# A change to a kernel

A Trainium2 kernel in raw Bass. Each change is traced through the code before it is run; then its result is given, and at the end why.

## The inputs

From the reference program:

~~~python
D_MODEL = 1024
BATCH = 1
SEQ = 512
DEPTH = 1
GRID_W = 64
CTX_LEN = 256
D_FF = 2816
MACARON_WEIGHT = 0.5
S5_WIDTH = 512
S5_GROUP = 16
S5_GROUPS = S5_WIDTH // S5_GROUP
S5_STATE = 64
GLA_HEADS = 4
GLA_DK = 64
GLA_DV = 128
GLA_KEY = GLA_HEADS * GLA_DK
GLA_VAL = GLA_HEADS * GLA_DV
GLA_GATE_RANK = 16
GLA_GATE_NORM = 16.0
GLA_CHUNK = 64
N_DIR = 2
N_BRANCH = 2
N_MOD = 9
RMS_EPS = 1e-6
D_IN = S5_WIDTH + 2 * GLA_KEY + 2 * GLA_VAL + N_DIR * GLA_GATE_RANK + N_BRANCH * D_MODEL
kernel_name = 'hybrid_s5_gla_macaron_dit_layer'
f32 = jnp.float32
~~~

The reference program's inputs, by name, type and shape:

~~~text
x: float32 [1, 512, 1024]
c: float32 [1, 1024]
ctx: float32 [1, 256, 1024]
c_ctx: float32 [1024]
ada_w: float32 [1, 1024, 9216]
ada_b: float32 [1, 9216]
ffn1_norm: float32 [1, 1024]
ffn1_w_gate: float32 [1, 1024, 2816]
ffn1_w_up: float32 [1, 1024, 2816]
ffn1_w_down: float32 [1, 2816, 1024]
mix_norm: float32 [1, 1024]
w_in: float32 [1, 1024, 4128]
s5_lambda_re: float32 [1, 2, 32, 64]
s5_lambda_im: float32 [1, 2, 32, 64]
s5_log_dt: float32 [1, 2, 32]
s5_b_re: float32 [1, 2, 32, 64, 16]
s5_b_im: float32 [1, 2, 32, 64, 16]
s5_c_re: float32 [1, 2, 32, 16, 64]
s5_c_im: float32 [1, 2, 32, 16, 64]
s5_d: float32 [1, 512]
s5_glu_w: float32 [1, 512, 512]
s5_glu_b: float32 [1, 512]
s5_out: float32 [1, 512, 1024]
gla_gate_up: float32 [1, 2, 16, 256]
gla_gate_b: float32 [1, 2, 256]
gla_norm: float32 [1, 512]
gla_out: float32 [1, 512, 1024]
w_o: float32 [1, 1024, 1024]
ffn2_norm: float32 [1, 1024]
ffn2_w_gate: float32 [1, 1024, 2816]
ffn2_w_up: float32 [1, 1024, 2816]
ffn2_w_down: float32 [1, 2816, 1024]
final_norm: float32 [1024]
~~~

## The kernel

This version passes the check below. Parts that the changes do not touch are left out, as marked.

~~~python
from contextlib import ExitStack
import math
import numpy as np
import concourse.bass as bass
from concourse import mybir
F32 = mybir.dt.float32
F32R = mybir.dt.float32r
I32 = mybir.dt.int32
ALU = mybir.AluOpType
ACT = mybir.ActivationFunctionType
AX = mybir.AxisListType
P = 128
D = 1024
KD = D // P
FF = 2816
NL, NC = 512, 256
# ... lines 17 to 20 left out
NDIR = 2
DG = NDIR * G
# ... lines 23 to 40 left out
class Seg:
    def __init__(self, jobs, tiles, side, late=False):
        self.jobs, self.step = jobs, 2 if side else 1
        self.down0 = 2 * tiles * self.step
        self.count = self.down0 + (2 * KD if late else KD)
# ... lines 46 to 53 left out
class Part:
    def __init__(self, reps, tiles, side, late, segs, units, jobs):
# ... lines 56 to 60 left out
        self.jseg = Seg(0, tiles, side, late).count
# ... lines 62 to 86 left out
ADA_RING0, ADA_RING = 6, 2
# ... lines 88 to 96 left out
FOLD_ROWS = P // FOLD_BLOCKS
def fold_width(g):
    return D if ada_vecs(g) == 2 else D // 2
def folds_made(g):
# ... lines 101 to 106 stand in the diff
    return ADA_START if nth == 0 else None if nth == 1 else ADA_START + nth - 1
UNIT, JOB = {}, {}
def _number(table, parts):
    n = 0
    for name, count in parts:
        table[name] = n
        n += count
    table["end"] = n
_number(UNIT, [("ffn1", FFN_UNITS - 2), ("q0", 1), ("q1", 1), ("glr", 1), ("k", 2), ("v", 4), ("u", 4), ("r", 4),
               ("gb", 8), ("ga", 8), ("mb", 4), ("glu", 2), ("ma", 4), ("wo", 8), ("ffn2", FFN_UNITS)])
GLA_ORDER = [("ket", 0, 1), ("sc", 0, 1), ("u", 1, 1), ("kv", 0, 2), ("u", 2, 1), ("z", 2, 1),
             ("ket", 1, 1), ("sc", 1, 1), ("u", 3, 1), ("kv", 1, 2), ("z", 3, 1), ("u", 4, 1), ("r", 0, 1), ("out", 1, 4),
             ("ket", 2, 1), ("sc", 2, 1), ("u", 5, 1), ("kv", 2, 2), ("r", 1, 1),
             ("ket", 3, 1), ("sc", 3, 1), ("u", 6, 1), ("kv", 3, 2), ("u", 7, 1), ("r", 2, 1), ("out", 3, 4)]
GLA_JOBS = sum(count for _, _, count in GLA_ORDER)
# ... lines 122 to 128 stand in the diff
              ("norm3", 1), ("out", 4)])
NADA = 9 * KD
STAGES = [("group", 0), ("group", 1)]
for _m in range(1, PAIRS - 1):
# ... lines 133 to 161 left out
def _gla_jobs():
    n = JOB["gla"]
    for name, p, count in GLA_ORDER:
        GJ[(name, p)] = n
        n += count
# ... lines 167 to 182 left out
def last_user(n):
    for name, count, jobs in (("k", 2, JOB["k"]), ("q0", 1, JOB["q0"]), ("glr", 1, JOB["glr"]), ("q1", 1, JOB["q1"]), ("v", 4, JOB["v"]),
                              ("ga", 8, JOB["ga"]), ("wo", 4, JOB["wo"])):
        if UNIT[name] <= n < UNIT[name] + count:
# ... lines 187 to 213 left out
def build(nc, a, out):
    b_scr = nc.dram_tensor("b_scr", [DG, P, P], F32).ap()
    c_scr = nc.dram_tensor("c_scr", [P, DG, 9, GC], F32).ap()
# ... lines 217 to 222 left out
    def place(name, shape, dt, at=None):
        size = int(np.prod(shape[1:])) * 4
        off = top[0] if at is None else at
        t = nc.alloc_sbuf_tensor_at(name, shape, dt, offset=off)
        if at is None:
            top[0] += (size + 63) // 64 * 64
        assert off + size <= nc.sbuf_usable_end, (name, off + size)
        return t
    KB = 1024
# ... lines 232 to 241 left out
    ident = place("ident", [P, P], F32)
    ones = place("ones", [P, P], F32)
    vt = place("vt", [P, P], F32)
    mod = place("mod", [P, NADA, 2], F32)
# ... lines 246 to 251 stand in the diff
    nsgn = place("nsgn", [P, 1], F32)
    lam8 = place("lam8", [P, 2, DG], F32)
    gn_in = place("gn_in", [4, P], F32)
    gn = place("gn", [P, 4], F32)
# ... lines 256 to 265 left out
    fold_sb = place("fold_sb", [P, D], F32, at=fold_at)
# ... lines 267 to 269 left out
    ada_at = (nc.sbuf_usable_end - 4 * (ADA_RING + 2) * D) // 64 * 64
    ada_w = place("ada_w", [P, ADA_RING, D], F32, at=ada_at)
    ada_acc = place("ada_acc", [P, 2, D], F32, at=ada_at + 4 * ADA_RING * D)
    vecs = place("vecs", [P, P], F32, at=ada_at + 4 * ADA_RING * D)
# ... lines 274 to 297 left out
    lam_t = mix("lam_t", [P, 16, DG])
# ... lines 299 to 301 left out
    kz = place("kz", [P, NL], F32, at=x_at + 2 * KB)
    qz = [place("qz0", [P, 2, NL], F32, at=x_at + 4 * KB), place("qz1", [P, 2, NL], F32, at=ut_at + 8 * KB)]
    ke = place("ke", [P, NT], F32, at=x_at + 8 * KB)
    ket = place("ket", [P, 6, P], F32, at=x_at + 11 * KB)
    at_sb = place("at_sb", [P, 2, 2, 4, P], F32, at=x_at + 14 * KB)
    s_cur = place("s_cur", [P, 2, 2, DV], F32, at=x_at + 22 * KB)
    s_st = place("s_st", [P, 2, 8, DV], F32, at=ut_at)
    g_a = [place("g_a0", [P, NT], F32, at=stream_at), place("g_a1", [P, NT], F32, at=stream_at + 12 * KB)]
    g_b = place("g_b", [P, NT], F32, at=stream_at + 3 * KB)
    g_c = place("g_c", [P, NT], F32, at=stream_at + 6 * KB)
    g_d = place("g_d", [P, NT], F32, at=stream_at + 9 * KB)
    v_t = place("v_t", [P, 4, NT], F32, at=ut_at)
    gate_buf = place("gate_buf", [P, 2, NL], F32, at=v_at + 8 * KB)
    stream2 = [place(f"stream2_{b}", [P, 3, 4, P], F32, at=o)
               for b, o in enumerate((stream_at, stream_at + 6 * KB, glr_at))]
    lam_s = place("lam_s", [P, 2, SUP, DG], F32, at=glr_at)
    xs = place("xs", [P, NCH, DG], F32, at=xs_at)
# ... lines 319 to 323 left out
    y_hi = place("y_hi", [P, 4, NL], F32R, at=xs_at + 8 * KB)
    y_lo = place("y_lo", [P, 4, NL], F32R, at=xs_at + 16 * KB)
# ... lines 326 to 328 left out
    mb = place("mb", [P, KD, NL], F32, at=h_at + 16 * KB)
    yb_hi = place("yb_hi", [P, 4, NL], F32R, at=h_at + 32 * KB)
    yb_lo = place("yb_lo", [P, 4, NL], F32R, at=h_at + 40 * KB)
    gate_a = place("gate_a", [P, KD, NL], F32, at=scratch_at)
    m_hi = place("m_hi", [P, KD, NL], F32R, at=scratch_at)
    m_lo = place("m_lo", [P, KD, NL], F32R, at=v_at + 8 * KB)
    x_in = place("x_in", [P, 6, D], F32, at=h_at)
    ada_w0 = place("ada_w0", [P, ADA_RING0, D], F32, at=h_at + 24 * KB)
    ada_hi = place("ada_hi", [P, ADA_EARLY, D], F32, at=w_hi_at)
    ada_lo = place("ada_lo", [P, ADA_EARLY, D], F32, at=w_lo_at)
# ... lines 339 to 345 stand in the diff
            return (ada_hi, ada_lo)[k // ADA_EARLY][:, k % ADA_EARLY, :]
        return ada_w0[:, k, :] if k < ADA_RING0 else ada_last[:, k - ADA_RING0, :]
    s5p = [s5_at]
    def prep(name, shape):
        t = place(name, shape, F32, at=s5p[0])
        s5p[0] += (int(np.prod(shape[1:])) * 4 + 63) // 64 * 64
        assert s5p[0] <= ada_at, name
# ... lines 353 to 358 left out
    powers = prep("powers", [P, 2, 9, DG])
    pr, pis = powers[:, 0, :, :], powers[:, 1, :, :]
    pw = prep("pw", [P, 2, 9, 4])
    coef = prep("coef", [P, 2, DG])
# ... lines 363 to 371 left out
    s5t = place("s5t", [P, 16, DG], F32, at=s5t_at)
    lam_in = place("lam_in", [DG, 2, P], F32, at=s5t_at + 4 * KB)
    out_sb = place("out_sb", [P, 4, D], F32, at=h_at)
    xg = place("xg", [P, KD, NL], F32, at=h_at + 16 * KB)
    st_at = s5_at + 2 * NT * 4
    tx_hi = place("tx_hi", [P, 2, HK, HT], F32R, at=st_at)
    tx_lo = place("tx_lo", [P, 2, HK, HT], F32R, at=st_at + 8 * KB)
    part_sb = place("part_sb", [P, 2, 3, HT], F32, at=st_at + 16 * KB)
    assert st_at + 22 * KB <= ada_at
    wsum = place("wsum", [P, 2, 2, HK * P], F32, at=ada_at)
# ... lines 382 to 396 left out
    def lat(j):
        return ps[:, 2 * (j % 4), :]
    def ctx_(j):
        return ps[:, 2 * (j % 4) + 1, :]
# ... lines 401 to 415 left out
    def lam_p(c):
        return ps[:, 2 * c + 1, :].rearrange("p (k g) -> p k g", g=DG)
    def scan_part(c, shape):
        return ps[:, 5 + 2 * c, 0:int(np.prod(shape))].rearrange("p (k g) -> p k g", g=DG)
# ... lines 420 to 423 left out
    def both(j, n):
        return ps[:, 2 * (j % 4):2 * (j % 4) + 2, 0:n]
    def ada_cols(j, c0=0):
        return lat(j)[:, c0:c0 + 2 * KD].rearrange("p (t v) -> p t v", v=2)
# ... lines 428 to 455 left out
    with ExitStack() as es:
        def sem(name):
            return es.enter_context(nc.semaphore(name))
        job_done = sem("job_done")
        slot_read = [sem(f"slot_read{s}") for s in range(4)]
        w_here = [sem(f"w_here{s}") for s in range(4)]
        w_split = sem("w_split")
        hi_made = sem("hi_made")
        ada_here0 = [[sem(f"ada_first{g}_or_gate{g}_{k}") for k in range(KD)] for g in range(2)]
        gate_a_in, gate_b_in = ada_here0
# ... lines 466 to 472 stand in the diff
        consts = sem("consts")
        small_in = sem("small_in")
        vec_in = sem("vec_in")
        s5_in = sem("s5_in")
# ... lines 477 to 483 left out
        silu_c = sem("silu_c")
# ... lines 485 to 518 left out
        s5_act = sem("s5_act")
# ... lines 520 to 577 left out
        def wait_read(eng, j):
            if j >= 4:
                eng.wait_ge(slot_read[j % 4], j // 4)
        def was_read(eng, j):
            eng.wait_ge(slot_read[j % 4], j // 4 + 1)
        def is_done(eng, j):
            eng.wait_ge(job_done, j + 1)
# ... lines 585 to 602 left out
        SMALL = 7
# ... lines 604 to 609 left out
        def _(sp):
# ... lines 611 to 625 left out
            for k in range(KD):
                sp.dma_start(first_tile(1, k), ada_src(1, k)).then_inc(ada_here0[1][k], 16)
            first_src = [a[w][0].rearrange("(k p) c -> p k c", p=P) for w in ("ffn1_w_gate", "ffn1_w_up")]
            for n in range(2):
                sp.dma_start(raw(n, KD, P), first_src[n][:, :, 0:P]).then_inc(w_here[n], 16)
                for k in range(4 * n, 4 * n + 4):
                    sp.dma_start(first_tile(0, k), ada_src(0, k)).then_inc(ada_here0[0][k], 16)
# ... lines 633 to 789 left out
            for t in range(4):
                for ready, c in ((out_low, slice(0, 512)), (out_high, slice(512, D))):
# ... lines 792 to 795 left out
        def _(pool):
            pool.sem_inc(w_split, 4)
            pool.memset(ident[:, :], 0.0).then_inc(pool_own, 1)
            pool.memset(ones[:, :], 1.0).then_inc(consts, 1)
            pool.memset(eps[:, :], EPS).then_inc(consts, 1)
            pool.memset(halfpi[:, :], math.pi / 2).then_inc(consts, 1)
            pool.wait_ge(pool_own, 1)
            pool.affine_select(out=ident[:, :], in_=ident[:, :], compare_op=ALU.not_equal, fill=1.0, base=0,
                               pattern=[[-1, P]], channel_multiplier=1).then_inc(consts, 1)
# ... lines 805 to 825 left out
            def ffn(units, jobs, parts_, fresh):
                def seg(part, i):
                    js = Seg(jobs + part.jobs, part.tiles, part.side)
                    for v in range(part.useg):
                        n = units + part.units + v
                        pool.wait_ge(w_here[n % 4], i * (4 * part.useg) + 16 * (n // 4 + 1))
                        if fresh and n < 4:
                            is_done(pool, JOB["row1"])
# ... lines 834 to 874 left out
        def _(pe):
            def split_mm(terms):
                last = None
                first = True
                for n, term in enumerate(terms):
# ... lines 880 to 883 left out
                    for q, (st, part) in enumerate(((sl, 0), (sh, 1), (sh, 0))):
                        for mv in moving:
                            last = pe.matmul(mv[2], st, mv[part], start=(first and q == 0),
                                             stop=(n == len(terms) - 1 and q == 2))
                    first = False
                return last
            def wv(s, k, c):
# ... lines 891 to 897 stand in the diff
                j = JOB["x"] + k
                wait_read(pe, j)
                for t in range(6):
                    if k == 0:
                        pe.wait_ge(x_here[t], 16)
                    last = transpose((lat, ctx_)[t // 3](j)[:, P * (t % 3):P * (t % 3) + P], x_in[:, t, P * k:P * k + P])
                last.then_inc(job_done, 1)
            def row_products(g):
                j = JOB[f"row{g}"]
                wait_read(pe, j)
# ... lines 908 to 932 stand in the diff
            for t in range(6):
# ... lines 934 to 944 stand in the diff
                if v % 2 == 0:
                    if v == 0:
                        pe.wait_ge(s5_in, i * (16 * 14) + 16 * 14)
                        for d in range(NDIR):
# ... lines 949 to 974 left out
            def ada_job(g, j):
                pe.wait_ge(acc_ok, ada_added(g, KD))
                wait_read(pe, j)
                ada_sums(ada_cols(j), g).then_inc(job_done, 1)
# ... lines 979 to 985 left out
            def norm_sum(j, n):
# ... lines 987 to 989 left out
                for t in range(n // P):
                    o = lat(j + 1)[:, P * t:P * t + P] if t < 4 else ctx_(j + 1)[:, P * (t - 4):P * (t - 3)]
                    last = pe.matmul(o, rstd_w[:, t, :], ident[:, :], start=True, stop=True)
# ... lines 993 to 999 left out
            def spread(o, tiles, made):
                pe.wait_ge(*made)
                for c, t in enumerate(tiles):
                    last = pe.matmul(o[:, P * c:P * c + P], root[:, t:t + 1].to_broadcast([P, P]), ident[:, :], start=True, stop=True)
# ... lines 1004 to 1010 left out
            def half_spread(h):
                pe.wait_ge(rstd_half_ok[h], 1)
                for t in range(2):
                    last = pe.matmul(rstd_half(h)[:, P * t:P * t + P], root[:, 2 * h + t:2 * h + t + 1].to_broadcast([P, P]), ident[:, :],
# ... lines 1015 to 1260 left out
            pe.wait_ge(small_in, 16 * (SMALL + 4))
# ... lines 1262 to 1462 left out
            def bank_read(q, name):
                if q < 2:
                    for j in range(down_job(0, 0) - 4, down_job(0, 0)):
                        if 2 * (j % 4) == 4 * q + "abc".index(name):
                            was_read(pe, j)
                    return
                m = q // 2 - 1 - (q % 2 == 0 or q == GROUPS - 1)
                for e, bank in enumerate(DOWN_BANKS[m] if m >= 0 else ()):
                    if bank == 4 * (q % 2) + "abc".index(name) and bank not in DOWN_BANKS[m][e + 1:]:
                        was_read(pe, down_job(m, e))
# ... lines 1473 to 1495 left out
            def down(m):
                banks, f = DOWN_BANKS[m], 2 * (m % 2)
                pe.wait_ge(gated_lo, 4 * m + 4)
                for e in range(KD):
# ... lines 1500 to 1503 left out
                    if banks[e] in banks[:e]:
                        was_read(pe, down_job(m, max(n for n in range(e) if banks[n] == banks[e])))
                    else:
                        pe.wait_ge(silu_ok, min(4 * m + 8, 4 * PAIRS) if banks[e] in (0, 1, 2) else min(4 * m + 6, 4 * PAIRS))
                        pe.wait_ge(gated_lo, 4 * PAIRS if m == PAIRS - 2 and banks[e] == 2 else 4 * m + 4)
                        if m == PAIRS - 1 and banks[e] in (0, 2):
                            was_read(pe, down_job(m - 1, 6 if banks[e] == 0 else 5))
# ... lines 1511 to 1533 left out
        def _(act):
            own = [0]
            def link(ins):
                own[0] += 1
                ins.then_inc(act_own, 1)
# ... lines 1539 to 1548 left out
            for q, name in enumerate(("s5_lambda_re", "s5_lambda_im")):
                for h in range(2):
                    act.dma_start(lam_in[:, q, SP5 * h:SP5 * h + SP5], a[name][0].rearrange("d g p -> (d g) p"))\
                        .then_inc(small_in, 16)
            act.dma_start(s5t[:, 0, :], a["s5_log_dt"][0].rearrange("d g -> (d g)").partition_broadcast(P))\
                .then_inc(small_in, 16)
            act.dma_start(gn_in[:, :], a["gla_norm"][0].rearrange("(r p) -> r p", p=P)).then_inc(small_in, 16)
            act.dma_start(dg5[:, :], a["s5_d"][0].rearrange("(g c) -> c g", c=GC),
                          allow_slow_non_contiguous=True).then_inc(small_in, 16)
            def row_squares(t):
                act.wait_ge(x_here[t], 16)
                act.activation(squares[:, t, :], x_in[:, t, :], ACT.Square, accum_out=root[:, t:t + 1]).then_inc(ms_ok, 1)
            for t in range(3):
                row_squares(t)
            j = JOB["vec"]
# ... lines 1564 to 1585 stand in the diff
                act.activation(s5t[:, 9, :], s5t[:, 6, :], ACT.Sin).then_inc(s5_act, 1)
                link(act.activation(s5t[:, 10, :], s5t[:, 6, :], ACT.Abs))
                act.activation(s5t[:, 11, :], s5t[:, 10, :], ACT.Sin, bias=halfpi[:, :], scale=-1.0).then_inc(s5_act, 1)
            def s5_side(i, f, j):
                act.wait_ge(b_out, i * 64 + 16 * (f + 1))
                if f == 0:
                    cv = ctx_(j).rearrange("p (d q c) -> p d q c", d=NDIR, q=2)
                    for o, q, sg in ((cm, 0, nsgn), (cms, 1, sgn)):
                        act.activation(o[:, :, :, :].rearrange("p d g c -> p d (g c)"), cv[:, :, q, :], ACT.Copy,
                                       scale=sg[:, 0:1])
                act.activation(bt_sb[:, :, :].rearrange("p g c -> p (g c)"), lat(j), ACT.Copy)\
# ... lines 1597 to 1603 left out
            def norm(q, j, n):
                if q == 3:
                    act.activation(oms[:, 0:1], eps[:, :], ACT.Sqrt)
                for k in range(KD):
                    was_read(act, (JOB["wo"], JOB["norm3"] - KD)[q - 2] + k)
                    act.wait_ge(ssq_ok, KD * (q - 1) + k - 1)
                    act.activation(silu[:, k % 2, 0:n], x[:, k, 0:n], ACT.Square).then_inc(sq_ok, 1)
                    if q == 3:
                        act.activation(xg[:, k, :], x[:, k, 0:n], ACT.Copy, scale=vt[:, 96 + k:97 + k])\
                            .then_inc(xg_ok, 1)
                is_done(act, j)
                act.activation(root[:, 0:n // P], lat(j)[:, 0:n // P], ACT.Sqrt, bias=eps[:, :], scale=1.0 / D)\
# ... lines 1616 to 1623 left out
            def ada_tile(g, k):
                s = k % ADA_RING
                act.wait_ge(acc_ok, ada_slot_free(g, k))
                act.dma_start(ada_w[:, s, :], ada_src(g, k)).then_inc(ada_here[s], 16)
            def fold_copies(g):
# ... lines 1629 to 1632 left out
                other = ada_vec(g, 1) if ada_vecs(g) == 2 else t[:, w:D]
                act.activation(fold_sb[0:64, 0:w], t[64:P, 0:w], ACT.Copy)
                act.activation(fold_sb[64:P, 0:w], other[0:64, 0:w], ACT.Copy).then_inc(fold_copied, 1)
            def fold_copies_again(g):
                act.wait_ge(folded, folds_made(g) - 1)
                t, w = ada_vec(g, 0), fold_width(g) // 2
                for r in (0, 64):
                    act.activation(fold_sb[r:r + 32, 0:w], t[r + 32:r + 64, 0:w], ACT.Copy)
                    last = act.activation(fold_sb[r + 32:r + 64, 0:w], t[r:r + 32, w:2 * w], ACT.Copy)
                last.then_inc(fold_copied, 1)
            def ffn(jobs, parts, n, act_base, blocks_of_h=None, tile_hi=None):
                def seg(part, i):
                    js = Seg(jobs + part.jobs, part.tiles, part.side)
                    g = ADA_START + part.segs + i
                    for f in range(part.tiles):
                        jg, ju = js.gu(2 * f), js.gu(2 * f + 1)
                        dst, src = silu[:, f % 2, 0:n], lat(jg)
                        if n == NT:
                            dst, src = dst.rearrange("p (b c) -> p b c", b=2), both(jg, 384)
                        act.wait_ge(job_done, (jg + 1) + i * part.jseg)
                        act.activation(dst, src, ACT.Silu).then_inc(slot_read[jg % 4], 1)
# ... lines 1654 to 1662 left out
                        if n == NT:
                            dst, src = dst.rearrange("p (b c) -> p b c", b=2), both(ju, 384)
                        if blocks_of_h and f == SEG - 1:
                            tile_hi(1)
                        if by_banks(part, f):
                            act.wait_ge(gu_half_ok, 1)
                            act.activation(*(t[:, 0, :] for t in (dst, src)), ACT.Copy).then_inc(act_half_ok, 1)
                            dst, src = (t[:, 1, :] for t in (dst, src))
                        act.wait_ge(gu_ok, i * SEG + (act_base + part.segs * SEG + f + 1))
                        act.activation(dst, src, ACT.Copy).then_inc(act_hi_ok, 1)
# ... lines 1673 to 1686 left out
                        seg(part, i)
            act.wait_ge(xn_ok, KD)
            act.wait_ge(shift_ok, 1)
            for k in range(KD):
                for c, v in ((slice(0, NL), 0), (slice(NL, NT), 1)):
                    ins = act.activation(h_hi[:, k, c], scaled[:, k, c], ACT.Identity, bias=mod[:, k, v:v + 1])
                ins.then_inc(h_hi_ok, 1)
            act.activation(s5t[:, 1, :], s5t[:, 0, :], ACT.Exp).then_inc(s5_act, 1)
            ffn(JOB["ffn1"], PARTS1, NT, 0)
            act.activation(oms[:, 0:1], eps[:, :], ACT.Sqrt)
            for k in range(KD):
                was_read(act, JOB["norm1"] - 2 * KD + k)
                if k >= 2:
                    act.wait_ge(ssq_ok, k - 1)
# ... lines 1701 to 1703 left out
            act.activation(root[:, 0:4], rows_lat(), ACT.Sqrt, bias=eps[:, :], scale=1.0 / D).then_inc(root_lat, 1)
            def ctx_square(k):
                was_read(act, JOB["norm1"] - KD + k)
# ... lines 1707 to 1719 left out
            act.activation(root[:, 4:6], rows_ctx(), ACT.Sqrt, bias=eps[:, :], scale=1.0 / D).then_inc(root_ctx, 1)
# ... lines 1721 to 1724 left out
            def evac_tokens(j, dst, n, rows, scale=1.0):
                is_done(act, j)
                ins = act.activation(w_major(dst[:, 0:NL]), row_major(lat(j)[0:rows, :]), ACT.Copy, scale=scale)
                if n == NT:
                    ins = act.activation(dst[:, NL:NT], ctx_(j)[0:rows, 0:NC], ACT.Copy)
                ins.then_inc(slot_read[j % 4], 1)
# ... lines 1731 to 1738 left out
            for d in range(2):
                for r in (RANK * d, RANK * (2 + d)):
                    act.dma_start(gate_up[r:r + RANK, d, :], a["gla_gate_up"][0, d]).then_inc(small_in, 16)
# ... lines 1742 to 1744 left out
            def softplus(p):
# ... lines 1746 to 1749 left out
                link(act.activation(g[:, :].rearrange("p (b c) -> p b c", b=2), both(GJ["z", p], 384), ACT.Abs,
                                    bias=vt[:, 124 + 2 * (p % 2) + p // 2:125 + 2 * (p % 2) + p // 2]))
# ... lines 1752 to 1761 left out
            def take_v(t):
                j = JOB["vt"] + t
                is_done(act, j)
                act.activation(v_sb[:, t, :], lat(j), ACT.Copy).then_inc(slot_read[j % 4], 1)
            def take_keys(p):
                j = GJ["ket", p]
                is_done(act, j)
                act.activation(ket[:, 0:4, :].rearrange("p t c -> p (t c)"), lat(j), ACT.Copy)
                act.activation(ket[:, 4:6, :].rearrange("p t c -> p (t c)"), ctx_(j)[:, 0:2 * P], ACT.Copy)\
                    .then_inc(slot_read[j % 4], 1)
            def take_u(p):
# ... lines 1773 to 1776 left out
                act.activation(u_t[:, q, :, c], by_place[:, ::-1, :], ACT.Copy).then_inc(slot_read[j % 4], 1)
            def take_out(p, parts=range(4)):
                for t in parts:
                    j = GJ["out", p] + t
                    is_done(act, j)
                    act.activation(o_sb[:, t, DV * (p - 1):DV * (p - 1) + 2 * DV].rearrange("p (b c) -> p b c", b=2),
                                   both(j, DV), ACT.Copy)\
                        .then_inc(slot_read[j % 4], 1)
                    was_read(act, j)
                    act.sem_inc(o_ok, 1)
            gates = [0]
            def take_gate(j, t):
# ... lines 1789 to 1795 left out
                was_read(act, j)
# ... lines 1797 to 1818 left out
            act.activation(r_sb[:, 0, :], lat(GJ["r", 0]), ACT.Copy).then_inc(slot_read[GJ["r", 0] % 4], 1)
# ... lines 1820 to 1822 left out
            def take_r(b):
# ... lines 1824 to 1826 left out
                act.activation(r_sb[:, b, :], lat(j), ACT.Silu).then_inc(slot_read[j % 4], 1)
# ... lines 1828 to 1838 left out
            for name, b, j in CHUNK_JOBS:
# ... lines 1840 to 1844 left out
                elif name == "r":
# ... lines 1846 to 1848 left out
                    act.activation(r_sb[:, b, :], lat(j), ACT.Silu).then_inc(slot_read[j % 4], 1)
                else:
# ... lines 1851 to 1856 left out
                    act.activation(xs[:, 0:nctx, dgs], ctxs, ACT.Copy).then_inc(slot_read[j % 4], 1)
# ... lines 1858 to 1861 left out
            for c in range(4):
                was_read(act, CJ["ybt", c])
                act.activation(yb_hi[:, c, :], r_sb[:, c, :], ACT.Copy).then_inc(ybh_ok, 1)
# ... lines 1865 to 1872 left out
            for c in range(4):
# ... lines 1874 to 1879 left out
                act.activation(token_order(y32[:, c, :]), src, ACT.Copy).then_inc(yh_ok, 1)
            def gated(c):
                act.wait_ge(ya_ok, c + 1)
                act.activation(ya_hi[:, c, :], lat(MJ["glu", c]), ACT.Copy).then_inc(yah_ok, 1)
            for c in range(4):
                j = MJ["glu", c]
                is_done(act, j)
                act.activation(lat(j), lat(j), ACT.Sigmoid, bias=vt[:, 120 + c:121 + c]).then_inc(glu_sig, 1)
# ... lines 1888 to 1890 left out
            for t in range(KD):
                act.wait_ge(m32_ok, t + 1)
                act.activation(m_hi[:, t, :], lat(JOB["ma"] + t), ACT.Copy).then_inc(mh_ok, 1)
# ... lines 1894 to 1929 left out
            def copy_h(n):
                if n == 0:
                    act.wait_ge(hb_ok, KD)
                for b in range(2):
                    act.activation(odd_bank(1 - n, b), two(h_hi[:, HK * n:HK * n + HK, HT:2 * HT], b).bitcast(F32), ACT.Copy)                        .then_inc(h_copied, 1)
            def tile_hi(t):
                for b in range(2):
                    act.wait_ge(t_made, 2 * t + b + 1)
                    act.activation(two(t_hi(T_ORDER[t]), b), odd_bank(T_BANKS[t], b), ACT.Copy).then_inc(t_hi_ok, 1)
# ... lines 1939 to 1944 left out
            def copy_a21(q):
# ... lines 1946 to 1951 left out
                act.activation(ps[:, 3, :], raw_block(q, 1, 0), ACT.Copy).then_inc(a21_copied, 1)
# ... lines 1953 to 1956 left out
            def prepare(b):
# ... lines 1958 to 1961 left out
                if kind == "down":
                    raw_here(act, stage_unit("down", n) + i // 2)
                    act.activation(down_half(w_hi, b), raw_down(n, i), ACT.Copy).then_inc(block_hi, 1)
                else:
# ... lines 1966 to 1969 left out
                    act.activation(half_of(w_hi, b), block_source(n, i), ACT.Copy).then_inc(block_hi, 1)
            def group(q):
                m = q // 2
                def part(i, bank):
# ... lines 1974 to 1976 left out
                    act.activation(part_sb[:, q % 2, i, :], bank_of(q, bank), ACT.Copy).then_inc(part_ok, 1)
                def quarter(n):
                    t, h, src = quarters_of(q)[n]
                    c = slice(HT * h, HT * h + HT)
                    if q % 2 == 0:
# ... lines 1982 to 1987 left out
                        act.activation(silu[:, t, c], src, ACT.Silu).then_inc(silu_ok, 1)
                    else:
                        act.wait_ge(gated_ok, 4 * m + n + 1)
                        act.activation(act_hi[:, 2 * (m % 2) + t, c], src, ACT.Copy).then_inc(gated_hi, 1)
# ... lines 1992 to 2014 left out
            for t in range(4):
                j = JOB["out"] + t
                is_done(act, j)
                act.activation(out_sb[:, t, 0:512], ctx_(j), ACT.Copy, scale=root[:, t:t + 1]).then_inc(out_low, 1)
        @block.vector
        def _(dve):
            own = [0]
            def link(ins):
                own[0] += 1
                ins.then_inc(dve_own, 1)
                dve.wait_ge(dve_own, own[0])
            TT, TS, STT = dve.tensor_tensor, dve.tensor_scalar, dve.scalar_tensor_tensor
            dve.memset(sgn[0:64, :], -1.0).then_inc(consts, 1)
# ... lines 2028 to 2036 stand in the diff
            for q in range(2):
                dve.sem_inc(c_out[q], 16)
            f = [s5t[:, q, :] for q in range(16)]
            dt, lr, li, th = f[1], f[2], f[3], f[6]
            def s5_lambda():
                j = JOB["lam"]
                is_done(dve, j)
                dve.tensor_copy(li, lat(j)[:, DG:2 * DG])
                dve.tensor_copy(gn[:, :], lat(j)[:, P:P + 4])
                TS(lr, lat(j)[:, 0:DG], -1e-4, None, ALU.min).then_inc(slot_read[j % 4], 1)
            def s5_angle():
                was_read(dve, JOB["lam"])
# ... lines 2049 to 2061 left out
            def s5_powers():
# ... lines 2063 to 2078 left out
                for n in (1, 2, 4):
                    re, im = pr[:, 1:n + 1, :], pis[:, 1:n + 1, :]
                    re_n, im_n = (w[:, n:n + 1, :].to_broadcast([P, n, DG]) for w in (pr, pis))
# ... lines 2082 to 2092 left out
            def s5_link(i, ins):
                s5_n[0] += 1
                ins.then_inc(s5_own, 1)
# ... lines 2096 to 2133 left out
            def s5_lags(i, h, j, read):
# ... lines 2135 to 2144 left out
                s5_link(i, TT(tmp, dg5[:, bass.ds(i * 8 + 4 * (h // 2), 4)].unsqueeze(2).to_broadcast([GC, 4, GC]),
                              ident[0:GC, 0:GC].unsqueeze(1).to_broadcast([GC, 4, GC]), ALU.mult))
                TT(kf[:, :, 7, :], kf[:, :, 7, :], tmp, ALU.add).then_inc(k_ok, 1)
            def ada_add(g, k):
                s = k % ADA_RING
                tile = ada_w[:, s, :]
                dve.wait_ge(ada_here[s], (g - ADA_START) * (16 * KD // ADA_RING) + 16 * (k // ADA_RING + 1))
                for v in range(ada_vecs(g)):
                    acc = ada_vec(g, v)
                    if k == 0:
                        TS(acc, tile, cs[:, k, v:v + 1], None, ALU.mult).then_inc(acc_ok, 1)
                    else:
                        dve.wait_ge(acc_ok, ada_added(g, k - 1) + v + 1)
                        STT(acc, tile, cs[:, k, v:v + 1], acc, ALU.mult, ALU.add).then_inc(acc_ok, 1)
# ... lines 2159 to 2184 left out
            def scale_cols(q, g_row):
                n = ada_vecs(3 * q + 1)
                STT(amul[:, q, :, 0:n], mod[:, 24 * q + 8:24 * q + 16, 0:n], 1.0,
                    vt[:, g_row:g_row + 8].unsqueeze(2).to_broadcast([P, 8, n]), ALU.add, ALU.mult).then_inc(cols_ok, 1)
# ... lines 2189 to 2203 left out
            def norm(q, n):
# ... lines 2205 to 2207 left out
                def xn(k):
                    if k >= 2:
                        dve.wait_ge(h_ok, KD * q + k - 1)
                    for c, v in parts:
                        ins = STT(gu[:, k % 2, c], x[:, k, c], amul[:, q, k, v:v + 1], rstd(j, c), ALU.mult, ALU.mult)
                    ins.then_inc(xn_ok, 1)
                    if k == KD - 1:
                        dve.wait_ge(xn_ok, KD * q + KD)
                        dve.sem_inc(slot_read[(j + 1) % 4], 1)
                dve.wait_ge(cols_ok, q + 1)
                xn(0)
                for k in range(KD):
# ... lines 2220 to 2223 left out
                    for c, v in parts:
                        ins = STT(h_lo[:, k, c], gu[:, k % 2, c], mod[:, 24 * q + k, v:v + 1],
                                  h_hi[:, k, c].bitcast(F32), ALU.add, ALU.subtract)
                    ins.then_inc(h_ok, 1)
            def tiles_of_h(f_):
# ... lines 2229 to 2234 left out
                def add(bank, part, k, h, op=ALU.add, flip=False, last=False):
                    for b in range(2):
                        o, term = odd_bank(bank, b), h_part(part, k, h, b)
                        ins = TT(o, *((term, o) if flip else (o, term)), op)
                        if last:
                            ins.then_inc(t_made, 1)
# ... lines 2241 to 2358 left out
            def ffn(jobs, parts, n, q, act_base):
                def seg(part, i):
# ... lines 2361 to 2371 left out
                    for f_ in range(tiles):
# ... lines 2373 to 2376 left out
                        if part.side:
                            if f_ == 0:
                                read(js.side(0))
                                dve.sem_inc(s5_in_used, 1)
# ... lines 2381 to 2409 left out
                        dve.sem_inc(slot_read[ju % 4], 1)
# ... lines 2411 to 2431 left out
                    for k in range(KD):
# ... lines 2433 to 2437 left out
                        ins = STT(x[:, k, 0:NL], lat(j), mod[:, g, 0:1], x[:, k, 0:NL], ALU.mult, ALU.add)
                        if n == NT:
                            ins = STT(x[:, k, NL:NT], ctx_(j)[:, 0:NC], mod[:, g, 1:2], x[:, k, NL:NT],
                                      ALU.mult, ALU.add)
                        ins.then_inc(slot_read[j % 4], 1)
# ... lines 2443 to 2529 left out
            def scaled_tile(k, j):
                for c, v in ((slice(0, NL), 0), (slice(NL, NT), 1)):
                    rs = lat(j) if v == 0 else ctx_(j)[:, 0:NC]
                    ins = STT(scaled[:, k, c], x[:, k, c], amul[:, 0, k, v:v + 1], rs, ALU.mult, ALU.mult)
                ins.then_inc(xn_ok, 1)
            for k in range(KD):
                j = JOB["x"] + k
                is_done(dve, j)
# ... lines 2538 to 2548 stand in the diff
            dve.wait_ge(cols_ok, 1)
# ... lines 2550 to 2562 stand in the diff
            dve.wait_ge(shift_ok, 1)
            dve.sem_inc(slot_read[j % 4], 1)
            for k in range(KD):
                dve.wait_ge(h_hi_ok, k + 1)
                for c, v in ((slice(0, NL), 0), (slice(NL, NT), 1)):
# ... lines 2568 to 2573 stand in the diff
            ffn(JOB["ffn1"], PARTS1, NT, 0, 0)
            norm_mixer()
            def cumulate(p):
                ti, d = p // 2, p % 2
                j = GJ["z", p]
                gb_col = vt[:, 124 + 2 * d + ti:125 + 2 * d + ti]
                is_done(dve, j)
                dve.wait_ge(z_a, p + 1)
                link(TS(g_b[:, :].rearrange("p (b c) -> p b c", b=2), both(j, 384), gb_col, 0.0, ALU.add, ALU.min))
                dve.sem_inc(slot_read[j % 4], 1)
# ... lines 2584 to 2599 left out
            def masked(p):
                d, j = p % 2, GJ["sc", p]
                is_done(dve, j)
                for hp in range(2):
                    ins = dve.copy_predicated(at_sb[:, d, hp, :, :],
                                              tri[:, d, :].unsqueeze(1).to_broadcast([P, 4, P]).bitcast(I32),
                                              (lat, ctx_)[hp](j).rearrange("p (t c) -> p t c", t=4))
                ins.then_inc(slot_read[j % 4], 1)
            def states(p):
# ... lines 2609 to 2612 left out
                for half in range(2):
# ... lines 2614 to 2633 left out
                    dve.sem_inc(slot_read[j % 4], 1)
                dve.sem_inc(s_ok, 1)
# ... lines 2636 to 2640 left out
            for j in (JOB["k"], JOB["k"] + 1, JOB["q0"], JOB["q1"]):
                was_read(dve, j)
# ... lines 2643 to 2663 left out
            for n in (1, 2, 4):
                re, im = (lam_s[:, c, 0:n, :] for c in range(2))
                re_n, im_n = (lam_s[:, c, n - 1:n, :].to_broadcast([P, n, DG]) for c in range(2))
# ... lines 2667 to 2677 left out
            was_read(dve, CJ["r", 3])
# ... lines 2679 to 2684 left out
            for b in range(12, 16):
                was_read(dve, CJ["xs", b])
# ... lines 2687 to 2728 left out
            dve.tensor_copy(hb[:, :, :], xs[:, NC // CH - 1:NC // CH - 1 + LCH, G:DG][:, ::-1, :]).then_inc(states_ok, 1)
# ... lines 2730 to 2741 left out
            for c in range(4):
# ... lines 2743 to 2745 left out
                if c % 2:
                    dve.wait_ge(yl_ok, c + 1)
                    dve.sem_inc(slot_read[MJ["yt", c // 2] % 4], 1)
# ... lines 2749 to 2763 left out
            def m_low(t):
# ... lines 2765 to 2768 left out
                dve.sem_inc(slot_read[j % 4], 1)
# ... lines 2770 to 2831 left out
            ada_bias(ada_cols(JOB["ada7"]), ADA_MIX).then_inc(slot_read[JOB["ada7"] % 4], 1)
# ... lines 2833 to 2865 left out
            for t in range(4):
                j = JOB["out"] + t
                is_done(dve, j)
                TS(out_sb[:, t, 512:D], lat(j), root[:, t:t + 1], None, ALU.mult).then_inc(out_high, 1)
# ... lines 2870 to 2888 left out
~~~

## The check

Each version is built for the chip and then run in the instruction-level simulator with its race detector on. The run must end, and the outputs must be finite and agree with the reference within bounds. A version can fail by a data race, a semaphore race, a deadlock, NaN or inf, wrong values, a read of memory that it has not written, or a refusal by the build. The simulator fills memory that was never written with NaN and refuses most reads of bytes that still belong to an earlier tile.

## Change 1, to the kernel above

~~~diff
--- before.py
+++ after.py
@@ -101,6 +101,9 @@
     return FOLDS * (g - ADA_START)
 def is_folded(g):
     return ADA_START < g < ADA_MIX
+STRIP = 32
+def row_strip(k, q):
+    return STRIP * (2 * (k % 2) + q)
 def ada_acc0(g):
     return 1 if g > ADA_MIX else 0
 def ada_summed(nth):
@@ -122,7 +125,7 @@
 MERGE_ORDER = [("y", 0), ("y", 1), ("y", 2), ("mb", 0), ("y", 3), ("mb", 1), ("y", 4), ("mb", 2), ("y", 5), ("mb", 3), ("y", 6),
                ("y", 7), ("mb", 4), ("yt", 0), ("yt", 1), ("mb", 5), ("mb", 6), ("glu", 0), ("glu", 1), ("glu", 2), ("glu", 3),
                ("mb", 7)]
-_number(JOB, [("vec", 1), ("x", KD), ("row1", 1), ("lam", 1), ("spread", 1), ("col1", 1), ("row0", 1), ("col0", 1), ("skip", 1),
+_number(JOB, [("vec", 1), ("x", KD), ("spread", 1), ("row1", 1), ("col1", 1), ("row0", 1), ("col0", 1), ("lam", 1), ("skip", 1),
               ("ffn1", FFN1_JOBS), ("norm1", 0), ("q0", 1), ("q1", 1), ("glr", 1), ("k", 2), ("z0", 1), ("z1", 1),
               ("v", 4), ("u0", 1), ("vt", 6), ("gla", GLA_JOBS), ("chunks", 23), ("gb", 6), ("ga", 8), ("merge", len(MERGE_ORDER)),
               ("ma", KD), ("wo", KD), ("ada7", 1), ("wo_b", 4), ("ffn2", FFN2_JOBS),
@@ -246,6 +249,7 @@
     amul = place("amul", [P, 3, KD, 2], F32)
     cs = place("cs", [P, KD, 2], F32)
     fold_ones = place("fold_ones", [P, FOLD_BLOCKS], F32)
+    strip_sel = place("strip_sel", [P, 2, 2], F32)
     eps = place("eps", [P, 1], F32)
     halfpi = place("halfpi", [P, 1], F32)
     sgn = place("sgn", [P, 1], F32)
@@ -339,7 +343,8 @@
     ada_last = place("ada_last", [P, KD - ADA_RING0, D], F32, at=scratch_at + 24 * KB)
     squares = place("squares", [P, 6, D], F32, at=scratch_at)
     scaled = place("scaled", [P, KD, NT], F32, at=scratch_at)
-    ada_row = place("ada_row", [2, 2, D], F32, at=ada_at + 4 * ADA_RING * D)
+    ada_row = place("ada_row", [P, 2, D // 2], F32, at=ada_at + 4 * ADA_RING * D)
+    cs_wide = place("cs_wide", [P, KD, STRIP], F32, at=ada_at + 4 * ADA_RING * D + 4 * KB)
     assert scratch_at + 32 * KB <= s5_at
     def first_tile(g, k):
         if g:
@@ -466,7 +471,6 @@
         GATE_IN = 2 * 16
         ada_here = [sem(f"ada_here{s}") for s in range(ADA_RING)]
         row_ok = sem("row_ok")
-        row_half_ok = sem("row_half_ok")
         acc_ok = sem("acc_ok")
         fold_copied = sem("fold_copied")
         folded = sem("folded")
@@ -891,7 +895,7 @@
                 return [w[:, s, 0:k * c].rearrange("p (k c) -> p k c", k=k) for w in (w_hi, w_lo)]
             def transpose(o, i):
                 return pe.transpose(o, i, ident[0:i.shape[0], 0:i.shape[0]])
-            pe.wait_ge(consts, 8)
+            pe.wait_ge(consts, 10)
             pe.wait_ge(vec_in, 16 * 9)
             transpose(lat(JOB["vec"])[:, 0:P], vecs[:, :]).then_inc(job_done, 1)
             for k in range(KD):
@@ -908,25 +912,17 @@
                 for k in range(KD):
                     pe.wait_ge(ada_here0[g][k], 16)
                     for q in range(2):
-                        last = pe.matmul((lat, ctx_)[q](j)[0:2, :], cs[:, k, :], first_tile(g, k)[:, 512 * q:512 * q + 512],
-                                         start=(k == 0), stop=(k == KD - 1))
+                        r = row_strip(k, q)
+                        last = pe.matmul(lat(j)[r:r + STRIP, :], cs_wide[:, k, :], first_tile(g, k)[:, 512 * q:512 * q + 512],
+                                         start=(k < 2), stop=(k >= KD - 2))
                 last.then_inc(job_done, 1)
-            def turn_row(g, count):
+            def turn_row(g):
                 j = JOB[f"col{g}"]
                 wait_read(pe, j)
                 for t in range(KD):
-                    if g == 0 and t == KD // 2:
-                        pe.wait_ge(row_half_ok, 1)
-                    last = transpose(ada_cols(j)[:, t, :], ada_row[:, g, P * t:P * t + P])
-                last.then_inc(job_done, count)
-            pe.wait_ge(silu_c, 1)
-            row_products(1)
-            j = JOB["lam"]
-            pe.wait_ge(small_in, 16 * SMALL)
-            wait_read(pe, j)
-            transpose(lat(j)[:, 0:DG], lam_in[:, 0, :])
-            transpose(lat(j)[:, P:P + 4], gn_in[:, :])
-            transpose(lat(j)[:, DG:2 * DG], lam_in[:, 1, :]).then_inc(job_done, 1)
+                    q, c = t // 4, P * (t % 4)
+                    last = pe.matmul(ada_cols(j)[:, t, :], ada_row[:, g, c:c + P], strip_sel[:, q, :], start=True, stop=True)
+                last.then_inc(job_done, 1)
             j = JOB["spread"]
             wait_read(pe, j)
             pe.wait_ge(root_inv, 1)
@@ -934,11 +930,19 @@
                 o = lat(j)[:, P * t:P * t + P] if t < 4 else ctx_(j)[:, P * (t - 4):P * (t - 3)]
                 last = pe.matmul(o, root[:, t:t + 1].to_broadcast([P, P]), ident[:, :], start=True, stop=True)
             last.then_inc(job_done, 1)
+            pe.wait_ge(silu_c, 1)
+            row_products(1)
             pe.wait_ge(row_ok, 1)
-            turn_row(1, 1)
+            turn_row(1)
             row_products(0)
             pe.wait_ge(row_ok, 2)
-            turn_row(0, 2)
+            turn_row(0)
+            j = JOB["lam"]
+            pe.wait_ge(small_in, 16 * SMALL)
+            wait_read(pe, j)
+            transpose(lat(j)[:, 0:DG], lam_in[:, 0, :])
+            transpose(lat(j)[:, P:P + 4], gn_in[:, :])
+            transpose(lat(j)[:, DG:2 * DG], lam_in[:, 1, :]).then_inc(job_done, 2)
             def s5_side(i, v, j):
                 h = v // 2
                 pe.wait_ge(bp_ok, i * 8 + (v + 1))
@@ -1564,22 +1568,21 @@
             is_done(act, j)
             act.activation(vt[:, :], lat(j)[:, 0:P], ACT.Copy).then_inc(slot_read[j % 4], 1)
             was_read(act, j)
+            act.wait_ge(consts, 10)
             for v, row in enumerate((104, 112)):
-                ins = act.activation(cs[:, :, v], vt[:, row:row + 8], ACT.Silu)
+                act.activation(cs[:, :, v], vt[:, row:row + 8], ACT.Silu)
+                ins = act.activation(cs_wide[:, :, v], vt[:, row:row + 8], ACT.Silu)
             ins.then_inc(silu_c, 1)
             for t in range(3, 6):
                 row_squares(t)
             act.wait_ge(ms_ok, 6)
             act.activation(root[:, :], root[:, :], ACT.Sqrt, bias=eps[:, :], scale=1.0 / D).then_inc(root_ok, 1)
-            j = JOB["row1"]
-            is_done(act, j)
-            act.activation(ada_row[:, 1, :].rearrange("p (b c) -> p b c", b=2), both(j, 512)[0:2], ACT.Copy)\
-                .then_inc(slot_read[j % 4], 1)
-            was_read(act, j)
-            act.sem_inc(row_ok, 1)
-            j = JOB["row0"]
-            is_done(act, j)
-            act.activation(ada_row[:, 0, 0:512], lat(j)[0:2, :], ACT.Copy).then_inc(row_ok, 1)
+            for g in (1, 0):
+                j = JOB[f"row{g}"]
+                is_done(act, j)
+                act.activation(ada_row[:, g, :], lat(j), ACT.Copy).then_inc(slot_read[j % 4], 1)
+                was_read(act, j)
+                act.sem_inc(row_ok, 1)
             def s5_trig():
                 act.wait_ge(s5_dve, 1)
                 act.activation(s5t[:, 8, :], s5t[:, 4, :], ACT.Exp).then_inc(s5_act, 1)
@@ -2028,9 +2031,13 @@
             dve.memset(sgn[64:128, :], 1.0).then_inc(consts, 1)
             dve.memset(nsgn[0:64, :], 1.0).then_inc(consts, 1)
             dve.memset(nsgn[64:128, :], -1.0).then_inc(consts, 1)
+            dve.memset(cs_wide[:, :, :], 0.0).then_inc(consts, 1)
             link(dve.memset(fold_ones[:, :], 0.0))
             for b in range(FOLD_BLOCKS):
                 dve.memset(fold_ones[FOLD_ROWS * b:FOLD_ROWS * b + FOLD_ROWS, b:b + 1], 1.0)
+            dve.wait_ge(consts, 9)
+            first, second = (ident[:, 64 * h:64 * h + 64].rearrange("p (q c) -> p q c", q=2)[:, :, 0:2] for h in range(2))
+            TT(strip_sel[:, :, :], first, second, ALU.add).then_inc(consts, 1)
             dve.sem_inc(s5_in_used, 1)
             dve.sem_inc(b_out, 16)
             dve.sem_inc(k_out, 16)
@@ -2538,11 +2545,11 @@
                 dve.tensor_copy(x[:, k, :].rearrange("p (b c) -> p b c", b=2), both(j, 384)).then_inc(slot_read[j % 4], 1)
             dve.wait_ge(root_ok, 1)
             dve.reciprocal(root[:, :], root[:, :]).then_inc(root_inv, 1)
-            s5_lambda()
             j = JOB["col1"]
             is_done(dve, j)
             link(ada_bias(ada_cols(j), 1))
             dve.sem_inc(slot_read[j % 4], 1)
+            dve.sem_inc(slot_read[JOB["skip"] % 4], 1)
             scale_cols(0, 72)
             for k in range(KD - 4, KD):
                 was_read(dve, JOB["x"] + k)
@@ -2550,13 +2557,7 @@
             for k in range(KD):
                 scaled_tile(k, JOB["spread"])
             dve.wait_ge(xn_ok, KD)
-            dve.sem_inc(slot_read[JOB["spread"] % 4], 2)
-            j = JOB["row0"]
-            is_done(dve, j)
-            dve.tensor_copy(ada_row[:, 0, 512:D], ctx_(j)[0:2, :]).then_inc(row_half_ok, 1)
-            dve.wait_ge(row_half_ok, 1)
-            dve.wait_ge(row_ok, 2)
-            dve.sem_inc(slot_read[j % 4], 1)
+            dve.sem_inc(slot_read[JOB["spread"] % 4], 1)
             j = JOB["col0"]
             is_done(dve, j)
             ada_bias(ada_cols(j), 0).then_inc(shift_ok, 1)
@@ -2568,6 +2569,7 @@
                     ins = STT(h_lo[:, k, c], scaled[:, k, c], mod[:, k, v:v + 1], h_hi[:, k, c].bitcast(F32),
                               ALU.add, ALU.subtract)
                 ins.then_inc(h_ok, 1)
+            s5_lambda()
             for k in range(5):
                 ada_add(ADA_START, k)
             s5_angle()
~~~

### Trace

1. Hunks in order.
 - New `STRIP = 32` and `row_strip`, which gives a start partition.
 - `JOB` is reordered, so the PSUM slots of spread, row1, col1, row0 and col0 change.
 - `strip_sel` [P,2,2] is new.
 - `ada_row` becomes [P,2,512], and `cs_wide` [P,8,32] is placed 4 KB behind it.
 - `row_half_ok` goes.
 - PE waits for `consts` 10. Row products go to four strips of one bank, `turn_row` becomes a selecting matmul, spread moves first, and lam moves behind `turn_row(0)` with `then_inc(job_done, 2)`.
 - ACT writes `cs_wide` and copies both rows whole.
 - DVE memsets `cs_wide` and builds `strip_sel`.
 - DVE credits `skip` after col1, drops its half copy of row0, and runs `s5_lambda()` after the `h_lo` loop.

2. Job numbers: vec 0, x 1..8, spread 9, row1 10, col1 11, row0 12, col0 13, lam 14, skip 15, ffn1 from 16. `job_done` is 9 after x, then 10, 11, 12, 13, 14, and lam's +2 makes 16. `is_done(lam)` needs 15, which only lam's increment reaches. ffn1 then starts from 16, as its numbering needs.

3. Do the slot credits balance?
 - Slot 0: jobs 0, 4, 8, and 12 from ACT, so 4.
 - Slot 1: 1, 5, 9 (`dve.sem_inc(slot_read[JOB["spread"] % 4], 1)`), and 13 after `shift_ok`, so 4.
 - Slot 2: 2, 6, 10 (ACT), 14 (`s5_lambda`), so 4.
 - Slot 3: 3, 7, 11, and the new line for skip, so 4.
 
 Jobs 16..19 wait for 4 each. The skip credit comes after the linked `ada_bias`, so bank 6 has been read by then. These counts agree.

4. Can the new order deadlock? Spread waits for `root_inv`, which needs ACT's Sqrt and DVE's x copies, and neither waits for a row. Col0 (slot 1) waits for 3, which needs `scaled_tile`, which needs col1, which PE issued earlier. Lam waits for slot 2 at 3, which is ACT's row1 copy. Job 18 waits for slot 2 at 4, which is `s5_lambda`, which needs `h_hi_ok` from ACT, which needs `shift_ok`. No cycle appears.

5. Row products by hand.
 - k=0: q=0 writes partitions 0:32, q=1 writes 32:64, both with start.
 - k=1: 64:96 and 96:128, both with start.
 - k=4 adds to 0:32 and 32:64.
 - k=7 ends 64:96 and 96:128.
 
 Do the starts in one bank clear each other? The Trainium skill's PSUM page says a first matmul clears bits for the bank over only the quadrants that it writes, so the four groups are independent. They all use full K, so no two row tiles meet. Starts at 0, 32, 64 and 96 are legal column tiles. All 128 partitions are written before ACT's `lat(j)` copy.

6. Is the selection right? `strip_sel[p,q,v]` is `ident[p,32q+v] + ident[p,64+32q+v]`, so it is 1 at p = 32q+v and p = 64+32q+v. That sums the even-k and odd-k strips of half q. For t=5, q=1 and c=128, which is column 640 of the full row. The values hold. The repeated starts in one bank touch separate columns and nothing accumulates later.

7. `consts`: Pool gives ones, eps, halfpi and ident (4). DVE gives four sign memsets and `cs_wide` (5). `dve.wait_ge(consts, 9)` needs all of them, since the tenth comes from the instruction behind it. PE and ACT at 10 need everything. The TT's two inputs both start at partition 0.

8. Aliasing. `ada_row` covers bytes 0..4095 and `cs_wide` 4096..5119 of the `ada_acc` area. `vecs` covers 0..511 and is read before any row copy. `ada_add(ADA_START, 0)` overwrites the area only after `is_done(col0)`, behind the last PE reads of both. `cs_wide` is zeroed before ACT's writes by the `consts` wait, and `silu_c` sits on ACT's last write.

9. Could moving lam later let `lam_in` be overwritten? `scaled` has exactly the bytes of `squares` (24 KB at `scratch_at`), which ACT writes from the start while `lam_in` is being loaded. The address `s5t_at` is left out, so no more is claimed. `strip_sel` adds 64 bytes and the total cannot be formed.

10. The moved lam block took `pe.wait_ge(small_in, 16 * SMALL)` with it. Seven transfers feed that semaphore: four for `lam_in`, then `s5t[:, 0, :]`, `gn_in` and `dg5`. Who used that wait indirectly? Lam's readers still follow it. Another reader is ACT's `act.activation(s5t[:, 1, :], s5t[:, 0, :], ACT.Exp)`, directly after the `h_hi` loop. It reads bytes that the `s5_log_dt` DMA writes.

11. Before the change PE passed `small_in` 112 ahead of lam (job 10). ACT's `is_done(row0)`, and `shift_ok` behind col0, both came later and carried that order. Now PE's sequence is spread, row1, col1, row0, col0, and only then `pe.wait_ge(small_in, 112)`. ACT's waits before Exp are `x_here`, vec done (`vec_in`, `consts`), `ms_ok`, row1 done (11), row0 done (13), `was_read` of vec, row1 and row0, `xn_ok` 8 and `shift_ok` 1. DVE raises `shift_ok` after col0 (`job_done` 14), and `s5_lambda()` now runs after `h_ok`, so DVE passes nothing on about `small_in` either.

12. Does issuing the DMA from ACT's queue order it? The DMA page says the only ordering a kernel author has is the completion semaphore at its full count. The lines from the small loads through the row copies, and from the `h_hi` loop to Exp, show no ACT wait on `small_in`. Some ACT lines are left out, mostly inside function bodies; whether one waits there is not visible. `s5_angle` needs `s5_act` after Exp, so it cannot help earlier.

13. Weighing. The slots, strips, selection and aliases hold. What remains is a DMA write of `s5t[:, 0, :]` that nothing printed orders with ACT's Exp read. The bytes probably arrive in time, so the values may be fine, but the race detector looks for order. The forecast is a data race on `s5t`, with hidden ACT waits as the main doubt.

Verdict before the run: it fails with a data race (chance of passing: 14 in 100).

### Result

The version failed with a data race.

~~~text
RaceCondition: Single-core race (core 0)
READ(s5t_158) without proper synchronization with prior op WRITE(s5t_158) that updates small_in to 80, but this READ only waited on small_in >= 0. The prior op is SDMA packets on HWDGE queue of Activation (qActDynamicHW) engines 0,1,2,3,4,5,6,7,8,9,10,11,12,13,14,15 (#13 on engine 0).
Prior Instruction I-10780 : ACT DMACopy out=[dt.float32@s5t_158_set:[[1024, 128], [1, 64]]] in=[dt.float32@in_s5_log_dt_dram_set:[[0, 128], [1, 64]]] queue=qActDynamicHW mode=Copy oob_is_err=True cce_op=AluOpType.bypass single_packet=False ant_dge_precooked=True  update:S[small_in]+=16
Current Instruction I-10831 : ACT Activation out=[dt.float32@s5t_158_set+64:[[1024, 128], [1, 64]]] in=[dt.float32@s5t_158_set:[[1024, 128], [1, 64]], 0, 1, 0] func=ActivationFunctionType.Exp  update:S[s5_act]++1
~~~

## Trying a fix

Steps 10 to 12 found this fault. The READ is ACT's Exp, I-10831, with small_in >= 0; the WRITE is the s5_log_dt load, I-10780, the fifth small transfer, hence 80. A repair is to give Exp a wait for all seven, 112. PE's later wait still covers lam_in, gn_in and dg5's DVE reader.

~~~diff
--- before.py
+++ after.py
@@ -1695,4 +1695,5 @@
                     ins = act.activation(h_hi[:, k, c], scaled[:, k, c], ACT.Identity, bias=mod[:, k, v:v + 1])
                 ins.then_inc(h_hi_ok, 1)
+            act.wait_ge(small_in, 16 * SMALL)
             act.activation(s5t[:, 1, :], s5t[:, 0, :], ACT.Exp).then_inc(s5_act, 1)
             ffn(JOB["ffn1"], PARTS1, NT, 0)
~~~

ACT now waits for the full 112 before Exp, so the load has landed. All seven transfers are issued earlier on ACT and wait for nothing in this path, so no deadlock follows. The gate_up increments of small_in are issued by ACT behind this wait and are therefore safe. No space is added. The doubt is a second fault hidden by the first, such as a left-out wait on consts or a left-out overlap with lam_in. Chance of passing: 85 in 100.

The patched version passed the check.

The run confirms that the wait on ACT closes the race and that no second fault stood behind it in the check; the patched version was not run on a chip. The patch cures the fault and keeps the whole change. Exp needs one transfer, but on this shared semaphore a count below 112 does not tell which of the seven have landed, so ACT waits for all seven. No other printed place needs mending.

## Why change 1 failed

The deciding rule is in the DMA page of the Trainium skill: only the full completion increment shows that data has landed, and the issuing engine's own queue does not order it. In the kernel before the change the protection was indirect: PE's wait stood ahead of row0 and col0, so ACT's waits behind them carried the order. A late DMA on a chip would give Exp stale bytes; how often is not known.

The trace in hindsight. The forecast before the first run was right, and by the real cause. Steps 10 to 12 decided it, and they hold for the seven transfers issued before Exp. One sentence of step 10 is too narrow: eleven transfers feed `small_in` in all, since four `gate_up` loads add to it later, as `16 * (SMALL + 4)` shows. They are issued behind Exp, so the forecast is not affected.

Step 12 rested partly on left-out ACT lines; the message settles that none of them gave Exp a wait on `small_in`. Step 13's "probably arrive in time" is a guess that no run shows. Step 9 left the `lam_in` address open. The patched version passes with the same placement, slots, strips and `strip_sel`, so the check found nothing wrong in them.

To carry over. When a block holding a DMA wait is moved later on one engine, list every reader and every later writer of the bytes of every transfer counted by that semaphore, including those on other engines that relied on the wait only through `job_done` or another chained signal.
